# A change to a kernel

A Trainium2 kernel in raw Bass. Each change is traced through the code before it is run; then its result is given, and at the end why.

## The inputs

From the reference program:

~~~python
D_MODEL = 1024
BATCH = 1
SEQ = 256
DEPTH = 2
DEC_BATCH = 8
DEC_SEQ = 1
PAST_LEN = 256
PAGE_SIZE = 128
D_MIX = D_MODEL
HEAD_DIM = 64
GROUP_W = D_MIX // 4
C_A = GROUP_W
CONV_A_W = 31
H_B = GROUP_W // HEAD_DIM
DV_B = HEAD_DIM
DK_B = HEAD_DIM // 2
GLA_RANK = 16
GLA_TAU = 16.0
GLA_CHUNK = 64
C_C = GROUP_W
CONV_C_W = 3
H_D = GROUP_W // HEAD_DIM
DH_D = HEAD_DIM
Q_BLOCK = 128
FORGET_BIAS_INIT = 3.0
D_FF = ((8 * D_MODEL // 3 + 127) // 128) * 128
EPS = 1e-6
NEG_INF = -1e30
OFF_A = 0
N_A = 2 * C_A
OFF_B = OFF_A + N_A
N_B = 2 * H_B * DK_B + 2 * H_B * DV_B + GLA_RANK
OFF_C = OFF_B + N_B
N_C = 3 * C_C
OFF_D = OFF_C + N_C
N_D = 3 * H_D * DH_D + H_D
N_IN = OFF_D + N_D
kernel_name = 'hymba_style_conformer_gla_shortconv_fox_decoder_step'
F32 = jnp.float32
~~~

The reference program's inputs, by name, type and shape:

~~~text
x_prompt: float32 [1, 256, 1024]
x_sample: float32 [8, 1, 1024]
state_conv_a: float32 [2, 8, 30, 256]
state_gla: float32 [2, 8, 4, 32, 64]
state_conv_c: float32 [2, 8, 2, 256]
cache_k: float32 [2, 20, 128, 4, 64]
cache_v: float32 [2, 20, 128, 4, 64]
cache_logf: float32 [2, 20, 128, 4]
page_table: int32 [8, 2]
ffn1_pre_g: float32 [2, 1024]
ffn1_post_g: float32 [2, 1024]
ffn1_w_gate: float32 [2, 1024, 2816]
ffn1_w_up: float32 [2, 1024, 2816]
ffn1_w_down: float32 [2, 2816, 1024]
mix_pre_g: float32 [2, 1024]
mix_post_g: float32 [2, 1024]
w_in: float32 [2, 1024, 2836]
w_out: float32 [2, 1024, 1024]
a_conv_w: float32 [2, 31, 256]
a_conv_b: float32 [2, 256]
a_ln_g: float32 [2, 256]
a_ln_b: float32 [2, 256]
b_gate_w2: float32 [2, 16, 128]
b_gate_b: float32 [2, 128]
b_out_norm_g: float32 [2, 256]
c_conv_w: float32 [2, 3, 256]
d_forget_b: float32 [2, 4]
ffn2_pre_g: float32 [2, 1024]
ffn2_post_g: float32 [2, 1024]
ffn2_w_gate: float32 [2, 1024, 2816]
ffn2_w_up: float32 [2, 1024, 2816]
ffn2_w_down: float32 [2, 2816, 1024]
~~~

## The kernel

This version passes the check below. Parts that the changes do not touch are left out, as marked.

~~~python
from contextlib import ExitStack
import concourse.bass as bass
from concourse import mybir
F32 = mybir.dt.float32
F32R = mybir.dt.float32r
I32 = mybir.dt.int32
ALU = mybir.AluOpType
ACT = mybir.ActivationFunctionType
AX = mybir.AxisListType
P = 128
L = 2
D = 1024
TP, TD = 256, 8
NT = TP + TD
KD = D // P
FF = 2816
KF = FF // P
NPOOL, PAGE, NPAGES = 20, 128, 2
EPS = 1e-6
LN_HALF = -0.6931471805599453
TAPS_A, TAPS_C = 31, 3
H = 4
# ... lines 23 to 31 stand in the diff
UNITS = 168
GROUP = 3
LEAD = 3
DN_TILES = [8, 8, 6]
PAR = {}
_at = 0
for _n, _w in (("pre", 24), ("post", 24), ("acw", 62), ("acb", 2), ("alg", 2), ("alb", 2), ("ba", 1),
               ("bng", 2), ("ccw", 6), ("bf", 1), ("wa2", P)):
    PAR[_n] = _at
    _at += _w
NPAR = _at
# ... lines 43 to 50 left out
YB, YC, YD, YA = 0, 2, 4, 6
PATTERN = {"gu0": 4, "dn0": 12, "in": 24, "out": 8, "gu1": 4, "dn1": 12}
PAST = 16 * (3 + TD * NPAGES)
STORES = 12
# ... lines 55 to 61 stand in the diff
        "hg_hi": 8, "h_sq": 8, "h_acc": 9, "hg_ready": 8, "y_acc": 1, "y_sum": 1, "stored": 3}
def decoder_kernel(nc, ins, outs, per, tally):
    with ExitStack() as ctx:
        def sb(name, shape, dt=F32, scope=ctx):
            return scope.enter_context(nc.sbuf_tensor(name, shape, dt))
        resid = sb("resid", [P, KD, NT])
        hg_hi = sb("hg_hi", [P, KD, NT], F32R)
        hg_lo = sb("hg_lo", [P, KD, NT], F32R)
        yg = sb("yg", [P, KD, NT])
        ymix = yg
        raw = sb("raw", [P, RING, COLS])
        w_hi = sb("w_hi", [P, RING, COLS], F32R)
        w_lo = sb("w_lo", [P, RING, COLS], F32R)
        par_all = sb("par_all", [P, L, NPAR])
        par = sb("par", [P, NPAR])
# ... lines 77 to 87 left out
        with ExitStack() as scope:
            act_hi = sb("act_hi", [P, KF, NT], F32R, scope)
            act_lo = sb("act_lo", [P, KF, NT], F32R, scope)
            gate_s = sb("gate_s", [P, 2, NT], F32, scope)
# ... lines 92 to 98 stand in the diff
        lvf = lv[:, :, :].rearrange("p a b -> p (a b)")
        o_sq = lvf[:, 0:2 * NT].rearrange("p (a b) -> p a b", a=2)
# ... lines 101 to 140 left out
        ub = [ctx.enter_context(nc.psum_tensor(f"ub{i}", [P, 512], F32)) for i in range(2)]
        quad = ctx.enter_context(nc.psum_tensor("quad", [P, H * 512], F32))
        ub += [quad[:, h * 512:(h + 1) * 512] for h in range(2)]
        mb = [quad[:, h * 512:(h + 1) * 512] for h in range(2, 4)]
        mb += [ctx.enter_context(nc.psum_tensor(f"mb{i}", [P, 512], F32)) for i in range(6, 8)]
# ... lines 146 to 150 left out
        S = {n: ctx.enter_context(nc.semaphore(n)) for n in per}
# ... lines 152 to 158 left out
        def sig(name, times=1, n=1):
            tally[name] = tally.get(name, 0) + n * times
            return S[name], n
        def at(l, name, k):
            assert not isinstance(k, int) or k + INIT.get(name, 0) > 0, (name, k)
            return S[name], l * per[name] + k + INIT.get(name, 0)
        def const(name, cols, part=P):
            return con[0:part, CON[name]:CON[name] + cols]
# ... lines 167 to 172 stand in the diff
            def turn(i, reps):
                for s in range(pattern):
                    idx, ph, row = i * pattern + s + LEAD, phase, l
                    if reps == 1 and idx >= n:
                        ph, idx = ORDER[(ORDER.index(phase) + 1) % len(ORDER)], idx - n
                        row = l + 1 if phase == "dn1" else l
# ... lines 179 to 194 stand in the diff
                with eng.Fori(int(peel_first), turns - 1) as i:
                    turn(i, turns - 1 - peel_first)
            turn(turns - 1, 1)
        def pooled(phase, idx):
            return phase == "in" and idx in POOLED
        def pool_count(idx):
# ... lines 201 to 211 stand in the diff
                return
            if lead["phase"] in ("in", "out") and pooled(*turn_before(lead)):
                eng.wait_ge(*at(lead["layer"], "rest_half", pool_count(turn_before(lead)[1])))
            else:
                eng.wait_ge(S["split_done"], lead["number"] + 1)
            row = lead["row"] if isinstance(lead["row"], int) else eng.snap(lead["row"])
            eng.dma_start(raw[:, lead["slot"], 0:lead["width"]],
                          lead["weights"][bass.ds(row, 1), :, 0:lead["width"]].rearrange("a p c -> p (a c)"))\
               .then_inc(landed[lead["slot"]], 16)
        def round_unit(eng, lead, reps):
            if lead is None:
                return
# ... lines 224 to 230 stand in the diff
            if pooled(lead["phase"], lead["index"]):
                return
            w, slot = lead["width"], lead["slot"]
            eng.wait_ge(S["hi_ready"], lead["number"] + 1)
            eng.tensor_tensor(w_lo[:, slot, 0:w], raw[:, slot, 0:w], w_hi[:, slot, 0:w].bitcast(F32), ALU.subtract)\
               .then_inc(*sig("split_done", reps, 1 + pooled_just_before(lead)))
        def rest_halves(eng, l, n):
            eng.wait_ge(S["hi_ready"], l * UNITS + PHASES["in"][0] + n + 1)
            for half in range(2):
                part = slice(half * COLS // 2, (half + 1) * COLS // 2)
                eng.tensor_tensor(w_lo[:, n % RING, part], raw[:, n % RING, part], w_hi[:, n % RING, part].bitcast(F32), ALU.subtract)\
# ... lines 242 to 253 stand in the diff
                if ready:
                    ready(k0 + k)
                a_hi, a_lo = (w[:, slot, k * P:(k + 1) * P] for w in (w_hi, w_lo))
# ... lines 257 to 263 stand in the diff
            for k in range(KD):
                for s in range(GROUP):
                    m = widths[s]
                    if k == 0:
                        eng.wait_ge(S["split_done"], l * UNITS + PHASES[phase][0] + s + 1 + RING)
                    if s == 0:
                        eng.wait_ge(*at(l, ready, count + k + 1))
# ... lines 271 to 274 left out
                    mm = eng.matmul(out, a_lo, x_hi[:, k, :], start=False, stop=k == KD - 1)
# ... lines 276 to 279 left out
        def _(sp):
# ... lines 281 to 311 left out
            def load_values(l, e):
                page = page_row(l, e)
                if e % 8 == 0:
                    sp.wait_ge(*at(l, "d_dsc", e // 8 + 1))
                sp.dma_start(pages[:, e, :], ins["cache_v"][bass.ds(page, 1)].rearrange("a p c -> p (a c)"))\
                  .then_inc(*sig("values_in0" if e < 8 else "values_in1", n=16))
            def store(l, name, src, **kw):
                dst = outs[name][bass.ds(l, 1)]
# ... lines 320 to 326 stand in the diff
                if part == 1:
                    sp.wait_ge(*at(l, "a_in", 2))
                    store(l, "sa", a_dec[:, :, :, :].rearrange("p c b t -> p (c b t)"))
                    sp.dma_start(outs["pa"][bass.ds(l, 1)].rearrange("a p c t -> p (a c) t"), a_pad[:, :, TP:TP + TAPS_A - 1])\
                      .then_inc(*sig("stored", n=16))
                if part == 2:
                    sp.wait_ge(*at(l, "b_S", 3))
                    for h in range(H):
                        store(l, f"pb{h}", state[h * DK:(h + 1) * DK, 3, h * DV:(h + 1) * DV])
                if part == 3:
                    sp.wait_ge(*at(l, "c_z1", 3))
# ... lines 338 to 340 left out
            def mix(l, n):
                if n == 13:
                    sp.wait_ge(*at(l, "d_lf", 2))
                    store(l, "pf", lf[::32, 0:TP])
                    sp.dma_start(outs["sf"][bass.ds(l, 1)].rearrange("a (h b) o -> h (a b o)", h=H), lf[::32, TP:NT])\
                      .then_inc(*sig("stored", n=16))
                if n == 16:
                    sp.wait_ge(*at(l, "stored", 32))
                    for b in range(TD):
                        sp.dma_start(lfn[row_of(b):row_of(b) + H, :], outs["sf"][bass.ds(l, 1)].rearrange("a (h b) o -> b h (a o)", h=H)[b],
                                     allow_slow_non_contiguous=True).then_inc(*sig("lfn_in", n=16))
                if 15 <= n < 23:
                    for e in (2 * (n - 15), 2 * (n - 15) + 1):
                        load_values(l, e)
            for l in range(L):
                for phase in ORDER:
                    def turn(i, s, reps, lead):
# ... lines 358 to 374 left out
        def _(pe):
            def feed_forward(l, q):
# ... lines 377 to 384 left out
                if l == 0 and q == 0:
                    for s in range(GROUP):
                        pe.wait_ge(S["split_done"], s + 1 + RING)
                        multiply_unit(pe, ub[s][:, 0:NT], s, hg_hi, hg_lo, KD, 0, True, True, 1,
                                      ready=(lambda k: pe.wait_ge(S["hg_ready"], k + 1)) if s == 0 else None)
# ... lines 390 to 399 left out
                def down(i, s, reps):
                    n, part = i * 4 + s // 3, s % 3
# ... lines 402 to 404 left out
                    multiply_unit(pe, ub[s // 3 % 2][:, 0:NT], s % RING, act_hi, act_lo, DN_TILES[part], 8 * part,
                                  part == 0, part == 2, reps,
                                  ready=(lambda k: pe.wait_ge(*at(l, "act_lo", f * 22 + k + 1))) if s < 3 and reps == 1 else None)
# ... lines 408 to 421 left out
            def after(l, **counts):
                pe.wait_ge(setup, 16 * 3)
                for name, k in counts.items():
                    pe.wait_ge(*at(l, name, k))
            def rows(i):
# ... lines 427 to 433 stand in the diff
                    k_in, q_in = qk[:, i % 2, 1, :], qk[:, i % 2, 0, :]
                if i >= 1:
                    after(l, b_msk=i)
                for c in range(4):
                    for h in range(H):
                        r, col = slice(DK * h, DK * (h + 1)), h * 512 + c // 2 * CH
                        mm = pe.matmul(quad[rows(c % 2), col:col + CH], k_in[r, c * CH:(c + 1) * CH], q_in[r, c * CH:(c + 1) * CH],
                                       start=True, stop=True)
                mm.then_inc(*sig("b_sc"))
            def transposes(bank, src, name):
                for g in range(2):
                    for j in range(2):
# ... lines 446 to 452 stand in the diff
                    mm = pe.transpose(mb[3][:, g * P:(g + 1) * P], qk[:, 1, 1, g * P:(g + 1) * P], ident)
                mm.then_inc(*sig("b_kdT"))
            def gla_updates(l):
                after(l, b_vx=2 * TD, b_msk=7)
                for j in range(2):
                    mm = pe.matmul(mb[0][:, :], const("hvt", P * 2)[:, j * P:(j + 1) * P], v_diag[:, j * TD:(j + 1) * TD, :], start=j == 0, stop=j == 1)
                mm.then_inc(*sig("b_vb"))
                after(l, b_vt=1, b_kdt=1, b_msk=7)
                for c in range(4):
                    mm = pe.matmul((ub[2], mb[1])[c % 2][:, (c // 2) * TP:(c // 2 + 1) * TP], kdt[rows(c % 2), c // 2, :], vtok[rows(c % 2), c // 2, :],
                                   start=True, stop=True)
                mm.then_inc(*sig("b_kv"))
            def gla_outputs(l, half):
                if half == 0:
                    after(l, b_S=3, b_kvd=TD, b_msk=7, b_qe=1)
                for c in ((1, 0), (3, 2))[half]:
                    for j in range(2):
# ... lines 470 to 472 left out
                        for i in range(2):
                            h = 2 * j + i
                            mm = pe.matmul(out[rows(i), :], vtok[rows(c % 2), c // 2, h * DV:(h + 1) * DV],
# ... lines 476 to 478 left out
            def gla_decode(l):
                after(l, b_prod=TD)
                for b in range(TD):
                    for i in range(2):
                        mm = pe.matmul(mb[2][rows(i), 2 * b:2 * b + 2], st_tmp[:, b, :], const("hv", H * DV)[:, i * DV::2 * DV], start=True, stop=True)
                mm.then_inc(*sig("b_od"))
            def gla_norm(l):
                after(l, b_osq=1)
                for j in range(2):
                    mm = pe.matmul(mb[j][:, 0:NT], blk, o_sq[:, j, :], start=True, stop=True)
                mm.then_inc(*sig("b_gn"))
            def conv_sum(l):
                after(l, a_tap=2 * TAPS_A, a_db=1, d_sm=4)
                for c in range(2):
                    mm = pe.matmul(ub[2][:, 0:NT], ones, ymix[:, YA + c, :], start=c == 0, stop=c == 1)
                mm.then_inc(*sig("a_sum"))
            def conv_var(l):
                after(l, a_sq=1, d_pt=3)
                for c in range(2):
                    mm = pe.matmul(ub[3][:, 0:NT], ones, a_sqr[:, c, :], start=c == 0, stop=c == 1)
# ... lines 499 to 505 stand in the diff
                                  start=True, stop=False)
                    for h in range(H):
                        row = slice(32 * h, 32 * h + 1)
                        mm = pe.matmul(fox_bank[h][:, cols], ones[row, :], cf[row, 0:n], start=False, stop=True)
                        if q0:
                            mm.then_inc(*sig("d_sc"))
            def fox_transposes(l, h):
# ... lines 513 to 515 left out
                for i in range(3):
                    mm = pe.transpose(turned_bank[h][:, i * P:(i + 1) * P], sm[:, h, i * P:(i + 1) * P], ident)
                mm.then_inc(*sig("d_pT"))
            def fox_outputs(l):
                after(l, d_pt=4, d_vt=1, d_dt=1)
                for h in range(H):
                    out = mb[2][rows(h % 2), h // 2 * TP:(h // 2 + 1) * TP]
                    pe.matmul(out, vtok[:, 0, h * DV:(h + 1) * DV], smT[:, h, 0:TP], start=True, stop=False)
                    mm = pe.matmul(out[:, P:TP], vtok[:, 1, h * DV:(h + 1) * DV], smT[:, h, TP:3 * P], start=False, stop=True)
                mm.then_inc(*sig("d_o"))
            def decode_scores(l, u):
                after(l, d_qd=4, keys_in=256, b_kdt=1)
                for j in range(2):
                    for v in range(4):
                        at_q = (j * TD + 4 * u + v) * 32
                        mm = pe.matmul(mb[3][32 * v:32 * v + 32, 0:TP], qd[:, at_q:at_q + 32],
# ... lines 532 to 537 left out
            def decode_back(l):
                after(l, d_dp=1)
                for g in range(NPAGES):
                    mm = pe.transpose(mb[3][:, g * P:(g + 1) * P], sd[:, g * PAGE:(g + 1) * PAGE], ident)
                mm.then_inc(*sig("d_dpT"))
            def decode_spread(l):
                after(l, d_dp=2, d_vt=1)
                for j in range(2):
                    mm = pe.matmul(mb[2][:, TD * j:TD * (j + 1)], const("heads", 2 * P)[:, j * P:(j + 1) * P], p_new[:, :], start=True, stop=True)
                mm.then_inc(*sig("d_dpn"))
            def decode_outputs(l, u):
                after(l, d_ptd=1, **{f"values_in{u}": 128})
                for g in range(NPAGES):
                    for v in range(4):
                        mm = pe.matmul(mb[3][32 * v:32 * v + 32, u * TP:(u + 1) * TP], ptd[:, g, 32 * v:32 * v + 32],
                                       pages[:, (4 * u + v) * NPAGES + g, :], start=g == 0, stop=g == 1)
                mm.then_inc(*sig("d_dpv"))
            def decode_gather(l):
                after(l, d_dall=1)
                for j in range(2):
                    for u in range(2):
                        mm = pe.matmul(mb[3][:, TD * j:TD * (j + 1)], d_all[:, u, j * P:(j + 1) * P], const("dec", TD), start=u == 0, stop=u == 1)
                mm.then_inc(*sig("d_dg"))
# ... lines 561 to 567 stand in the diff
                    gla_tokens(l)
                if n == 13:
                    gla_updates(l)
                if n == 14:
                    decode_scores(l, 0)
                    decode_scores(l, 1)
                if n == 15:
                    gla_outputs(l, 1)
                if n == 17:
                    decode_new(l)
                    gla_norm(l)
                if n == 18:
# ... lines 580 to 586 stand in the diff
                    decode_spread(l)
                    decode_outputs(l, 0)
                if n == 22:
                    decode_outputs(l, 1)
                    for h in range(H):
                        fox_transposes(l, h)
                if n == 23:
                    conv_var(l)
                    decode_gather(l)
                    fox_outputs(l)
            def mix_inside(l, n):
                if n == 15:
                    gla_outputs(l, 0)
                if n == 16:
                    gla_decode(l)
                if n == 18:
                    fox_scores(l, 0)
            def mixer(l):
# ... lines 605 to 620 stand in the diff
                for n in range(GROUP, KD):
                    pe.wait_ge(S["split_done"], l * UNITS + PHASES["out"][0] + n + 1 + RING)
                    if n >= 4:
                        pe.wait_ge(*at(l, "y_scaled", 8 + n - 3))
                    multiply_unit(pe, ub[n % 4][:, 0:NT], n % RING, ym_hi, ym_lo, KD, 0, True, True, 1)
# ... lines 626 to 634 left out
        def _(act):
# ... lines 636 to 699 left out
            def after(l, **counts):
                for name, k in counts.items():
                    act.wait_ge(*at(l, name, k))
# ... lines 703 to 710 left out
            def level_decays(l, i):
                after(l, b_D=2 * i if i < 7 else 13)
                if i >= 3:
                    after(l, b_kt=i - 2)
                act.activation(lv[:, 2 + i % 2, :], lv[:, i % 2, :], ACT.Exp, scale=1 / GLA_TAU).then_inc(*sig("b_E"))
            def mix(l, n):
                if n == 3:
# ... lines 718 to 727 stand in the diff
                    act.activation(eb[:, :], bc[:, :], ACT.Exp, scale=1 / GLA_TAU).then_inc(*sig("b_eb"))
                    level_decays(l, 1)
                if 6 <= n <= 11:
# ... lines 731 to 742 stand in the diff
                               .then_inc(*sig("b_vx"))
                if n == 13:
                    after(l, b_vT=1)
                    act.activation(vtok[:, :, :].rearrange("p a b -> p (a b)"), mb[2][:, :], ACT.Copy).then_inc(*sig("b_vt"))
                    after(l, b_kdT=1)
                    act.activation(kdt[:, :, :].rearrange("p a b -> p (a b)"), mb[3][:, 0:TP], ACT.Copy).then_inc(*sig("b_kdt"))
                    after(l, past=PAST)
                    for b in range(TD):
                        act.activation(st[:, b, :], st[:, b, :], ACT.Copy, scale=eb[:, TP + b:TP + b + 1]).then_inc(*sig("b_sde"))
                if n == 14:
# ... lines 753 to 759 stand in the diff
                            act.activation(spots[rows(i)], proj[rows(i), DQ + j, TP:NT].rearrange("p (u v) -> p u v", u=2), ACT.Copy)\
                               .then_inc(*sig("d_qd"))
                    after(l, b_sd=1)
                    for b in range(TD):
                        act.activation(st_tmp[:, b, :], st[:, b, :], ACT.Copy, scale=proj[:, BQ, TP + b:TP + b + 1]).then_inc(*sig("b_prod"))
                if n == 16:
                    after(l, b_o=1)
                    o = ymix[:, YB:YB + 2, 0:TP].rearrange("p j (g c t) -> p j g c t", g=2, c=2)
                    for c in range(2):
                        act.activation(o[:, :, :, c, :].rearrange("p j g t -> p g j t"), mb[c][:, 0:TP].rearrange("p (g j t) -> p g j t", g=2, j=2),
                                       ACT.Copy).then_inc(*sig("b_og"))
# ... lines 771 to 823 left out
            def round_mixed(l, first):
                after(l, **{YB: dict(b_y=1), YA: dict(a_y=2), YD: dict(d_y=1, d_dy=1), YC: dict(c_y=1, c_y1=1)}[first])
                for k in (first, first + 1):
                    act.activation(ym_hi[:, k, :], ymix[:, k, :], ACT.Copy).then_inc(*sig("ym_hi"))
            def probabilities(l, h):
                after(l, d_pT=h + 1)
                act.activation(smT[:, h, :], turned_bank[h][:, 0:3 * P], ACT.Copy).then_inc(*sig("d_pt"))
            def mixer(l):
                def inp(i, s, reps, lead):
                    if s >= 1:
# ... lines 834 to 840 stand in the diff
                    if n == 0:
# ... lines 842 to 848 stand in the diff
            act.wait_ge(started, 5)
            def first_rounded(k):
                act.wait_ge(x_in[k // 4], 16 * (1 + (k < 4)))
                act.activation(hg_hi[:, k, :], resid[:, k, :], ACT.Copy, scale=gain0[:, k:k + 1]).then_inc(S["hg_hi"], 1)
# ... lines 853 to 874 left out
        def _(dve):
# ... lines 876 to 926 left out
            def after(l, **counts):
                for name, k in counts.items():
                    dve.wait_ge(*at(l, name, k))
# ... lines 930 to 933 left out
            def level_exponents(l, i):
# ... lines 935 to 937 left out
                if i == 7:
                    b, out = (t.rearrange("p (n m) -> p n m", m=CH) for t in (bc[:, 0:TP], out))
                    dve.tensor_tensor(out, b[:, :, CH - 1:CH].to_broadcast([P, TP // CH, CH]), b, ALU.subtract).then_inc(*sig("b_D"))
# ... lines 941 to 943 left out
                mid = b[:, :, 0, m - 1:m].to_broadcast([P, TP // (2 * m), m])
# ... lines 945 to 951 stand in the diff
                dve.tensor_tensor(qk[:, i % 2, first:, :], proj[:, BQ + first:BK + 1, 0:TP],
                                  lv[:, 2 + i % 2, :].unsqueeze(1).to_broadcast([P, 2 - first, TP]), ALU.mult).then_inc(*sig("b_kt"))
            def level_mask(l, i):
# ... lines 955 to 958 left out
                if i == 0:
                    dve.tensor_tensor(out, found, mask, ALU.mult).then_inc(*sig("b_msk"))
# ... lines 961 to 976 left out
                            dve.scalar_tensor_tensor(out, x, w, early if t <= EARLY_TAPS else late, ALU.mult, ALU.add).then_inc(*sig("a_tap"))
            def mix(l, n):
                if n == 4:
# ... lines 980 to 982 left out
                    dve.tensor_tensor_scan(bc[:, 0:TP], const("rst", TP), la[:, 0:TP], 0.0, ALU.mult, ALU.add).then_inc(*sig("b_bc"))
                    dve.tensor_copy(bc[:, TP:NT], la[:, TP:NT]).then_inc(*sig("b_bc"))
                    after(l, b_bc=2)
# ... lines 986 to 989 left out
                    level_keys(l, n - 4)
# ... lines 991 to 997 stand in the diff
                    dve.tensor_tensor(lf[:, :], lf[:, :], lft[:, :], ALU.subtract).then_inc(*sig("d_lf"))
                if n == 9:
                    after(l, d_lf=2)
                    dve.tensor_tensor_scan(cf[:, 0:TP], const("ones", TP, FGW), lf[:, 0:TP], 0.0, ALU.mult, ALU.add).then_inc(*sig("d_cf"))
                if n == 10:
# ... lines 1003 to 1009 stand in the diff
                       .then_inc(*sig("a_in"))
                if n == 13:
                    after(l, b_eb=1)
                    dve.tensor_tensor(qe[:, :], proj[:, BQ, 0:TP], eb[:, 0:TP], ALU.mult).then_inc(*sig("b_qe"))
                if n == 14:
                    after(l, b_kv=1)
                    for c in range(2):
                        dve.tensor_tensor(state[:, c::2, :], (ub[2], mb[1])[c][:, :].rearrange("p (g v) -> p g v", g=2),
                                          const("hv", H * DV).unsqueeze(1).to_broadcast([P, 2, H * DV]), ALU.mult).then_inc(*sig("b_kvm"))
                    after(l, b_kvm=2)
                    for c in range(1, 4):
                        if c > 1:
                            after(l, b_S=c - 1)
                        dve.scalar_tensor_tensor(state[:, c, :], state[:, c - 1, :], eb[:, (c + 1) * CH - 1:(c + 1) * CH], state[:, c, :],
                                                 ALU.mult, ALU.add).then_inc(*sig("b_S"))
# ... lines 1025 to 1031 stand in the diff
                        r = slice(CH * i, CH * (i + 1))
                        dve.tensor_tensor(spots[r, 0, i, :, :, :], proj[r, DQ:DQ + 2, TP:NT].rearrange("p j (u v) -> p j u v", u=2),
                                          proj[r, DKK:DKK + 2, TP:NT].rearrange("p j (u v) -> p j u v", u=2), ALU.mult).then_inc(*sig("d_pm"))
                if n == 17:
                    after(l, past=PAST, lfn_in=128)
                    dve.tensor_tensor_scan(tail[:, :], const("ones", TP), lfp[:, :], 0.0, ALU.mult, ALU.add).then_inc(*sig("d_ct"))
                    after(l, d_ct=1)
                    dve.tensor_tensor(dstat[:, 0:1], tail[:, TP - 1:TP], lfn[:, :], ALU.add).then_inc(*sig("d_ct"))
# ... lines 1040 to 1051 left out
                    dve.tensor_reduce(ymix[:, YA:YA + 2, TP:NT], a_prod[:, :, :, :], AX.X, ALU.add).then_inc(*sig("a_dr"))
# ... lines 1053 to 1062 left out
                if n == 20:
# ... lines 1064 to 1071 left out
                    dve.tensor_tensor(ymix[:, YB:YB + 2, :], ymix[:, YB:YB + 2, :], o_rs[:, :, :], ALU.mult).then_inc(*sig("b_y"))
                if n == 21:
                    short_conv(l, 0)
                if n == 22:
                    after(l, a_sum=1)
# ... lines 1077 to 1083 stand in the diff
                    rest_mixed(l, YB)
                    after(l, d_dpv=2)
# ... lines 1086 to 1097 left out
            def behind(l, n):
                if n in TAPS:
                    conv_taps(l, *TAPS[n])
                if n == 21:
                    for h in range(H):
                        after(l, d_ex=2 * h + 2)
                        dve.reciprocal(stats[:, 2, h::H], stats[:, 1, h::H]).then_inc(*sig("d_ri"))
                        after(l, d_ri=h + 1)
                        for b, part in ((0, slice(0, P)), (1, slice(P, 3 * P))):
                            dve.tensor_scalar(sm[:, h, part], sm[:, h, part], stats[:, 2, b * H + h:b * H + h + 1], None, ALU.mult).then_inc(*sig("d_pn"))
# ... lines 1108 to 1114 stand in the diff
                after(l, **{name: 3})
                done = ("c_t", "c_t1")[c]
                for t in range(TAPS_C):
# ... lines 1118 to 1120 left out
                        else:
                            dve.scalar_tensor_tensor(y_t, z_t1, w[t], y_t, ALU.mult, ALU.add).then_inc(*sig(done))
# ... lines 1123 to 1129 stand in the diff
                    dve.wait_ge(*at(l, "ym_hi", k + 1))
                    dve.tensor_tensor(ym_lo[:, k, :], ymix[:, k, :], ym_hi[:, k, :].bitcast(F32), ALU.subtract)\
                       .then_inc(*sig("ym_ready"))
            def biased(l, h):
                after(l, d_sc=h + 1)
                dve.scalar_tensor_tensor(sm[:, h, :], fox_bank[h][:, 0:3 * P], DV ** -0.5, const("tri", 3 * P), ALU.mult, ALU.add).then_inc(*sig("d_sm"))
            def mixer(l):
                def evacuate(n):
                    m = IN_WIDTH[n]
                    dve.wait_ge(S["unit_done"], l * UNITS + PHASES["in"][0] + n + 1 + RING)
                    dve.tensor_tensor(proj[0:m, n, :], unit_bank(n)[0:m, 0:NT], rs_h[0:m, :], ALU.mult).then_inc(*sig("proj"))
                def inp(i, s, reps, lead):
                    if s <= GROUP:
                        rest_unit(dve, lead, reps)
                    if s == 1:
                        dve.wait_ge(*at(l, "rh_ready", 4))
                    if s == 12:
# ... lines 1147 to 1159 stand in the diff
                boundary(l, 1)
            dve.memset(sm[:, 0, :], 1.0).then_inc(started, 1)
# ... lines 1162 to 1164 left out
            for k in range(KD):
                if k == 4:
                    rest_unit(dve, first_unit(0), 0)
                dve.wait_ge(S["hg_hi"], k + 1)
# ... lines 1169 to 1227 left out
            def after(l, **counts):
                for name, k in counts.items():
                    pool.wait_ge(*at(l, name, k))
# ... lines 1231 to 1279 left out
    sb = r["sb"].reshape(L, H, DK, TD, DV).transpose(0, 3, 1, 2, 4)
# ... lines 1281 to 1289 left out
LAST = {"hg_hi": 8, "h_sq": 8, "h_acc": 9, "hg_ready": 8, "z_ready": KD - LAST_TILES, "h_ready": KD - LAST_TILES, "hi_ready": LEAD, "split_done": LEAD}
PERS = {
    "past": 304, "keys_in": 256, "stored": 192, "lfn_in": 128, "values_in0": 128, "values_in1": 128, "unit_done":
    168, "h_sum": 3, "y_sum": 3, "b_z": 1, "b_sc": 7, "b_vT": 1, "b_kdT": 1, "b_vb": 1, "b_kv": 1, "d_dsc": 2,
    "b_o": 1, "b_od": 1, "d_new": 1, "d_qd": 4, "d_dpn": 1, "d_dg": 1, "d_dall": 1, "d_sc": 4, "d_vT": 1, "b_gn": 1, "d_dpT": 1, "d_dpv": 2,
    "a_sum": 1, "d_pT": 4, "a_var": 1, "d_o": 1, "hi_ready": 168, "rh_ready": 6, "silu_ready": 44, "act_hi": 44,
    "y_sq": 24, "y_scaled": 24, "ry_ready": 6, "hg_hi": 24, "h_sq": 24, "b_qs": 1, "b_sp": 3, "b_eb": 1, "b_E":
# ... lines 1297 to 1304 stand in the diff
    "d_pm": 2, "c_z": 3, "c_t": 6, "c_y": 1
}
# ... lines 1307 to 1309 left out
def kernel(**inputs):
# ... lines 1311 to 1316 left out
    for f in (0, 1):
        gate, up = (packed(g[f"ffn{f + 1}_w_{n}"], KD, KF) for n in ("gate", "up"))
        gu = np.stack([gate, up], 1).reshape(L * 44, P, COLS)
        a[f"w_gu{f}"] = np.concatenate([gu, np.zeros((LEAD, P, COLS), f32)])
        dn = packed(g[f"ffn{f + 1}_w_down"], KF, KD)
        dn = np.concatenate([dn, np.zeros((L * KD, P, 2 * P), f32)], 2)
        a[f"w_dn{f}"] = np.ascontiguousarray(dn.reshape(L * KD, P, 3, COLS).transpose(0, 2, 1, 3)).reshape(L * 24, P, COLS)
    order = {YA: 0, YB: 2, YC: 4, YD: 6}
    rows = [order[t - t % 2] + t % 2 for t in range(KD)]
# ... lines 1326 to 1343 stand in the diff
    a["w_in"] = win.reshape(L * 24, P, COLS)
    def tiles(x):
        return x.reshape(L, -1, P).transpose(2, 0, 1)
    par = np.zeros((P, L, NPAR), f32)
    def put(name, x, off=0):
        par[0:x.shape[0], :, PAR[name] + off:PAR[name] + off + x.shape[2]] = x
    put("pre", tiles(g["mix_pre_g"]), 0)
# ... lines 1351 to 1353 left out
    put("post", tiles(g["mix_post_g"]), 8)
    put("post", tiles(g["ffn2_post_g"]), 16)
    put("acw", g["a_conv_w"].reshape(L, TAPS_A, 2, P).transpose(3, 0, 2, 1).reshape(P, L, 62))
    put("acb", tiles(g["a_conv_b"]))
    put("alg", tiles(g["a_ln_g"]))
    put("alb", tiles(g["a_ln_b"]))
    put("ba", tiles(g["b_gate_b"]))
# ... lines 1361 to 1367 stand in the diff
    def const(name, x):
        con[0:x.shape[0], CON[name]:CON[name] + x.shape[1]] = x
# ... lines 1370 to 1396 left out
~~~

## The check

Each version is built for the chip and then run in the instruction-level simulator with its race detector on. The run must end, and the outputs must be finite and agree with the reference within bounds. A version can fail by a data race, a semaphore race, a deadlock, NaN or inf, wrong values, a read of memory that it has not written, or a refusal by the build. The simulator fills memory that was never written with NaN and refuses most reads of bytes that still belong to an earlier tile.

## Change 1, to the kernel above

~~~diff
--- before.py
+++ after.py
@@ -23,9 +23,11 @@
 DK, DV, CH = 32, 64, 64
 GLA_TAU = 16.0
 COLS = KD * P
-ALR, FG, BQ, BK, AG, BG, AV, BV, DQ, DKK, DVV, CC, CX, CB = 0, 1, 2, 3, 4, 6, 8, 10, 12, 14, 16, 18, 19, 22
-IN_WIDTH = [16, 97] + [P] * 22
+ALR, FG, BQ, BK, AG, BG, AV, BV, DQ, DKK, DVV, CC, CX, CB = 0, 0, 1, 2, 3, 5, 7, 9, 11, 13, 15, 17, 18, 21
+IN_UNITS = 23
 FGW = 97
+ALR_ROWS = 17
+IN_WIDTH = [FGW] + [P] * (IN_UNITS - 1)
 RING = 4
 PHASES = {"gu0": (0, 44), "dn0": (44, 24), "in": (68, 24), "out": (92, 8), "gu1": (100, 44), "dn1": (144, 24)}
 ORDER = list(PHASES)
@@ -55,7 +57,7 @@
 WARM = 8
 LAST_TILES = 5
 FIRST_WARM = 11
-POOLED = tuple(range(14, 24))
+POOLED = tuple(range(14, 23))
 TAPS = {11: (0, 3), 12: (3, 7), 13: (7, 11), 15: (11, 17), 16: (17, 23), 17: (23, 27), 18: (27, 29), 19: (29, 31)}
 EARLY_TAPS = 3
 INIT = {"split_done": RING, "unit_done": RING, "gu_read": 4, "y_scaled": 2, "silu_ready": 2, "act_ready": 2, "act_lo": 2,
@@ -92,7 +94,7 @@
             up_s = sb("up_s", [P, 2, NT], F32, scope)
             silu_s = sb("silu_s", [P, 2, NT], F32, scope)
             act_s = sb("act_s", [P, 2, NT], F32, scope)
-        proj = sb("proj", [P, 24, NT])
+        proj = sb("proj", [P, IN_UNITS, NT])
         ym_hi = sb("ym_hi", [P, KD, NT], F32R)
         ym_lo = sb("ym_lo", [P, KD, NT], F32R)
         lv = sb("lv", [P, 6, TP])
@@ -167,6 +169,16 @@
         ident, ones, blk = const("ident", P), const("ones", P), const("blk", P)
         def tile_of(tiles, n):
             return tiles[:, n, :] if isinstance(n, int) else tiles[:, bass.ds(n, 1), :].rearrange("p a c -> p (a c)")
+        def no_unit(phase, idx):
+            return phase == "in" and idx == IN_UNITS
+        def counted(phase, idx):
+            return 2 if phase == "in" and idx == IN_UNITS - 1 else 1
+        def empty_turns(layer, phase, slot):
+            if slot != IN_UNITS % RING:
+                return 0
+            return layer + (phase in ("out", "gu1", "dn1"))
+        def parts_of(s):
+            return (s,) if s <= 18 else (19, 20) if s == 19 else (s + 1,)
         def steps(eng, phase, l, body, pattern=4, peel_first=False):
             first, n = PHASES[phase]
             turns = n // pattern
@@ -179,16 +191,16 @@
                     width = DN_TILES[(s + LEAD) % 3] * P if ph.startswith("dn") else COLS
                     if ph.startswith("dn") and ph != phase:
                         width = DN_TILES[idx % 3] * P
+                    if row == L or no_unit(ph, idx):
+                        body(i, s, reps, None)
+                        continue
                     if ph == "in":
                         width = KD * IN_WIDTH[idx]
-                    if row == L:
-                        body(i, s, reps, None)
-                        continue
                     body(i, s, reps, dict(
                         index=idx, phase=ph, layer=row,
                         weights=ins["w_" + ph], row=row * PHASES[ph][1] + idx, width=width,
                         slot=(s + LEAD) % RING, number=l * UNITS + first + i * pattern + s + LEAD,
-                        turn=l * (UNITS // RING) + first // RING + i * (pattern // RING) + (s + LEAD) // RING))
+                        turn=l * (UNITS // RING) + first // RING + i * (pattern // RING) + (s + LEAD) // RING - empty_turns(row, ph, (s + LEAD) % RING)))
             if peel_first:
                 turn(0, 1)
             if turns > 1 + peel_first:
@@ -201,11 +213,12 @@
             return 2 * POOLED.index(idx) + 2
         def turn_before(lead):
             if lead["phase"] == "out" and lead["index"] < RING:
-                return "in", lead["index"] + PHASES["in"][1] - RING
+                back = lead["index"] + PHASES["in"][1] - RING
+                return "in", back if back < IN_UNITS else back - RING
             return lead["phase"], lead["index"] - RING
         def pooled_just_before(lead):
             if lead["phase"] == "out":
-                return len(POOLED) if lead["index"] == 0 else 0
+                return len(POOLED) + PHASES["in"][1] - IN_UNITS if lead["index"] == 0 else 0
             return 0
         def load_unit(eng, lead, reps):
             if lead is None:
@@ -224,7 +237,7 @@
             w, slot = lead["width"], lead["slot"]
             eng.wait_ge(landed[slot], (lead["turn"] + 1) * 16)
             eng.wait_ge(S["unit_done"], lead["number"] + 1)
-            eng.activation(w_hi[:, slot, 0:w], raw[:, slot, 0:w], ACT.Copy).then_inc(*sig("hi_ready", reps))
+            eng.activation(w_hi[:, slot, 0:w], raw[:, slot, 0:w], ACT.Copy).then_inc(*sig("hi_ready", reps, counted(lead["phase"], lead["index"])))
         def rest_unit(eng, lead, reps):
             if lead is None:
                 return
@@ -242,12 +255,13 @@
                    .then_inc(*sig("rest_half"))
         def fourth_unit(l, phase):
             first = PHASES[phase][0]
-            return dict(index=3, phase=phase, layer=l, width=COLS, slot=3, number=l * UNITS + first + 3, turn=l * (UNITS // RING) + first // RING)
+            return dict(index=3, phase=phase, layer=l, width=COLS, slot=3, number=l * UNITS + first + 3,
+                        turn=l * (UNITS // RING) + first // RING - empty_turns(l, phase, 3))
         def final(l, q):
             return q == 2 and l == L - 1
         def first_unit(s):
             return dict(index=s, phase="gu0", layer=0, weights=ins["w_gu0"], row=s, width=COLS, slot=s, number=s, turn=0)
-        def multiply_unit(eng, out, slot, x_hi, x_lo, tiles, k0, first, last, reps, ready=None, inside=None):
+        def multiply_unit(eng, out, slot, x_hi, x_lo, tiles, k0, first, last, reps, ready=None, inside=None, count=1):
             for k in range(tiles):
                 if inside and k == tiles // 2:
                     inside()
@@ -257,7 +271,7 @@
                 eng.matmul(out, a_hi, x_hi[:, k0 + k, :], start=(first and k == 0), stop=False)
                 eng.matmul(out, a_hi, x_lo[:, k0 + k, :], start=False, stop=False)
                 mm = eng.matmul(out, a_lo, x_hi[:, k0 + k, :], start=False, stop=(last and k == tiles - 1))
-            mm.then_inc(*sig("unit_done", reps))
+            mm.then_inc(*sig("unit_done", reps, count))
         def unit_bank(n):
             return ub[n if n < 4 else n % 2]
         def multiply_first(eng, l, phase, x_hi, x_lo, banks, widths, ready, count):
@@ -320,7 +334,7 @@
                 sp.dma_start(dst.rearrange("a p c -> p (a c)"), src, **kw).then_inc(*sig("stored", n=16))
             def store_states(l, part):
                 if part == 0:
-                    sp.wait_ge(*at(l, "proj", 18))
+                    sp.wait_ge(*at(l, "proj", 17))
                     store(l, "kv", proj[:, DKK:DKK + 4, :].rearrange("p a b -> p (a b)"))
                     sp.wait_ge(*at(l, "b_sd", 1))
                     store(l, "sb", st[:, :, :].rearrange("p a b -> p (a b)"))
@@ -427,7 +441,7 @@
                 return slice(CH * i, CH * (i + 1))
             def gla_level(l, i):
                 if i == 0:
-                    after(l, b_qs=1, proj=4)
+                    after(l, b_qs=1, proj=3)
                     k_in, q_in = proj[:, BK, :], proj[:, BQ, :]
                 else:
                     after(l, b_kt=i)
@@ -446,7 +460,7 @@
                         mm = pe.transpose(bank[:, (2 * g + j) * P:(2 * g + j + 1) * P], src[:, j, g * P:(g + 1) * P], ident)
                 mm.then_inc(*sig(name))
             def gla_tokens(l):
-                after(l, proj=12)
+                after(l, proj=11)
                 transposes(mb[2], proj[:, BV:BV + 2, :], "b_vT")
                 after(l, b_kt=7)
                 for g in range(2):
@@ -499,7 +513,7 @@
                 mm.then_inc(*sig("a_var"))
             def fox_scores(l, part):
                 if part == 0:
-                    after(l, d_cf=2, proj=16, b_rs=2)
+                    after(l, d_cf=2, proj=15, b_rs=2)
                 for cols, q0, n in (((slice(0, P), 0, P), (slice(P, 3 * P), P, TP))[part],):
                     for h in range(H):
                         pe.matmul(fox_bank[h][:, cols], proj[rows(h % 2), DQ + h // 2, q0:q0 + P], proj[rows(h % 2), DKK + h // 2, 0:n],
@@ -561,7 +575,7 @@
             def mix(l, n):
                 if n == 3:
                     after(l, proj=1)
-                    pe.matmul(mb[2][:, 0:NT], par[0:16, PAR["wa2"]:PAR["wa2"] + P], proj[0:16, ALR, :], start=True, stop=True).then_inc(*sig("b_z"))
+                    pe.matmul(mb[2][:, 0:NT], par[0:ALR_ROWS, PAR["wa2"]:PAR["wa2"] + P], proj[0:ALR_ROWS, ALR, :], start=True, stop=True).then_inc(*sig("b_z"))
                 if 5 <= n <= 11:
                     gla_level(l, n - 5)
                 if n == 12:
@@ -580,7 +594,7 @@
                     fox_scores(l, 1)
                 if n == 20:
                     decode_back(l)
-                    after(l, proj=18, d_sm=4)
+                    after(l, proj=17, d_sm=4)
                     transposes(mb[2], proj[:, DVV:DVV + 2, :], "d_vT")
                 if n == 21:
                     conv_sum(l)
@@ -605,16 +619,17 @@
                 multiply_first(pe, l, "in", hg_hi, hg_lo, ub, IN_WIDTH, "hg_ready", 0)
                 pe.wait_ge(*at(l, "h_acc", 9))
                 pe.matmul(NORM, ones, h_acc[:, :], start=True, stop=True).then_inc(*sig("h_sum"))
-                for n in range(GROUP, 24):
+                for n in range(GROUP, IN_UNITS):
                     if pooled("in", n):
                         pe.wait_ge(*at(l, "rest_half", pool_count(n)))
                     else:
                         pe.wait_ge(S["split_done"], l * UNITS + PHASES["in"][0] + n + 1 + RING)
                     if n >= 4:
                         pe.wait_ge(*at(l, "proj", {4: 1, 5: 2}.get(n, n - 1)))
-                    multiply_unit(pe, unit_bank(n)[:, 0:NT], n % RING, hg_hi, hg_lo, KD, 0, True, True, 1, inside=lambda: mix_inside(l, n))
-                    mix(l, n)
-                pe.wait_ge(*at(l, "proj", 24))
+                    multiply_unit(pe, unit_bank(n)[:, 0:NT], n % RING, hg_hi, hg_lo, KD, 0, True, True, 1, inside=lambda: mix_inside(l, n), count=counted("in", n))
+                    for part in parts_of(n):
+                        mix(l, part)
+                pe.wait_ge(*at(l, "proj", IN_UNITS))
                 pe.wait_ge(*at(l, "d_pt", 4))
                 pe.wait_ge(*at(l, "a_cen", 2))
                 multiply_first(pe, l, "out", ym_hi, ym_lo, ub, [P] * GROUP, "ym_ready", 0)
@@ -718,10 +733,10 @@
                     after(l, b_z=1)
                     softplus(l, soft[:, :], mb[2][:, 0:NT], par[:, PAR["ba"]:PAR["ba"] + 1], "b_sp")
                 if n == 6:
-                    after(l, proj=2)
+                    after(l, proj=1)
                     softplus(l, lft[:, :], proj[0:FGW, FG, :], par[0:FGW, PAR["bf"]:PAR["bf"] + 1], "d_sp")
                 if n == 3:
-                    after(l, proj=3)
+                    after(l, proj=2)
                     act.activation(proj[:, BQ, :], proj[:, BQ, :], ACT.Copy, scale=DK ** -0.5).then_inc(*sig("b_qs"))
                 if n == 5:
                     after(l, b_bc=2)
@@ -731,12 +746,12 @@
                     level_decays(l, n - 4)
                 if n == 8:
                     act.preload_act_table(ACT.Sigmoid)
-                    after(l, proj=8)
+                    after(l, proj=7)
                     act.activation(proj[:, AG:AG + 2, :], proj[:, AG:AG + 2, :], ACT.Sigmoid).then_inc(*sig("a_sg"))
                     act.activation(sg[:, :, :], proj[:, BG:BG + 2, :], ACT.Sigmoid).then_inc(*sig("b_sg"))
                     act.preload_act_table_set("natural_log_exp_and_others")
                 if n == 12:
-                    after(l, proj=12)
+                    after(l, proj=11)
                     for j in range(2):
                         for b in range(TD):
                             act.activation(v_diag[:, j * TD + b, :], const("lvm", CH), ACT.Copy, scale=proj[:, BV + j, TP + b:TP + b + 1])\
@@ -753,7 +768,7 @@
                     after(l, b_vb=1)
                     for b in range(TD):
                         act.activation(st_tmp[:, b, :], mb[0][:, b * DV:(b + 1) * DV], ACT.Copy, scale=proj[:, BK, TP + b:TP + b + 1]).then_inc(*sig("b_kvd"))
-                    after(l, proj=14)
+                    after(l, proj=13)
                     for j in range(2):
                         for i in range(2):
                             spots = qd[:, 258 * j + i:258 * j + i + 264].rearrange("p (u x) -> p u x", u=2)[:, :, 0:128:32]
@@ -834,7 +849,8 @@
                         round_unit(act, lead, reps)
                     if s == 1:
                         input_norm(l, 1)
-                    mix(l, s)
+                    for part in parts_of(s):
+                        mix(l, part)
                 steps(act, "in", l, inp, 24)
                 def outp(i, n, reps, lead):
                     round_unit(act, lead, reps)
@@ -842,7 +858,6 @@
                         act.preload_act_table_set("natural_log_exp_and_others")
                     act.wait_ge(S["unit_done"], l * UNITS + PHASES["out"][0] + n + 1 + RING)
                     output_tile(l, 1, n, ub[n % 4], n % 2, reps)
-                mix(l, 24)
                 steps(act, "out", l, outp, 8)
                 boundary(l, 1)
             act.preload_act_table_set("natural_log_exp_and_others")
@@ -945,7 +960,7 @@
                 dve.tensor_tensor(out[:, :, 0, :], mid, b[:, :, 0, :], ALU.subtract).then_inc(*sig("b_D"))
                 dve.tensor_tensor(out[:, :, 1, :], b[:, :, 1, :], mid, ALU.subtract).then_inc(*sig("b_D"))
             def level_keys(l, i):
-                after(l, b_E=i, proj=4, b_qs=1)
+                after(l, b_E=i, proj=3, b_qs=1)
                 if i >= 3:
                     after(l, b_sc=i - 1)
                 first = 0 if i < 7 else 1
@@ -991,7 +1006,7 @@
                 if 5 <= n <= 10:
                     level_exponents(l, n - 3)
                 if n == 7:
-                    after(l, d_sp=3, proj=2)
+                    after(l, d_sp=3, proj=1)
                     dve.tensor_scalar(lf[:, :], proj[0:FGW, FG, :], par[0:FGW, PAR["bf"]:PAR["bf"] + 1], 0.0, ALU.add, ALU.min).then_inc(*sig("d_lf"))
                 if n == 8:
                     after(l, d_lf=1)
@@ -1003,7 +1018,7 @@
                     after(l, d_cf=1)
                     dve.tensor_scalar(cf[:, 0:TP], cf[:, 0:TP], -8.0, None, ALU.mult).then_inc(*sig("d_cf"))
                 if n == 11:
-                    after(l, a_sg=1, a_z=1, proj=10)
+                    after(l, a_sg=1, a_z=1, proj=9)
                     dve.tensor_tensor(a_pad[:, :, TAPS_A - 1:], proj[:, AV:AV + 2, 0:TP], proj[:, AG:AG + 2, 0:TP], ALU.mult).then_inc(*sig("a_in"))
                     after(l, past=PAST)
                     dve.tensor_tensor(a_dec[:, :, :, TAPS_A - 1], proj[:, AV:AV + 2, TP:NT], proj[:, AG:AG + 2, TP:NT], ALU.mult)\
@@ -1025,7 +1040,7 @@
                     after(l, b_kvd=TD, b_sde=TD)
                     dve.tensor_tensor(st[:, :, :], st[:, :, :], st_tmp[:, :, :], ALU.add).then_inc(*sig("b_sd"))
                 if n == 16:
-                    after(l, proj=16)
+                    after(l, proj=15)
                     dve.wait_ge(zeroed, 1)
                     spots = pm[:, :].rearrange("p (v x u j i) -> p x i j u v", v=4, x=4, u=2, j=2)
                     for i in range(2):
@@ -1077,7 +1092,7 @@
                     for c in range(2):
                         dve.scalar_tensor_tensor(ymix[:, YA + c, :], ub[2][:, 0:NT], -1.0 / 256, ymix[:, YA + c, :], ALU.mult, ALU.add)\
                            .then_inc(*sig("a_cen"))
-                    after(l, d_dpn=1, proj=18)
+                    after(l, d_dpn=1, proj=17)
                     dve.tensor_tensor(d_tmp[:, :].rearrange("p (j b) -> p j b", j=2), mb[2][:, 0:2 * TD].rearrange("p (j b) -> p j b", j=2),
                                       proj[:, DVV:DVV + 2, TP:NT], ALU.mult).then_inc(*sig("d_dt"))
                     short_conv(l, 1)
@@ -1108,7 +1123,7 @@
             def short_conv(l, c):
                 z, y, name = z_pad[:, c, :], ymix[:, YC + c, :], ("c_z", "c_z1")[c]
                 w = [par[:, PAR["ccw"] + c * TAPS_C + t:PAR["ccw"] + c * TAPS_C + t + 1] for t in range(TAPS_C)]
-                after(l, b_y=1, proj=20 + 2 * c)
+                after(l, b_y=1, proj=19 + 2 * c)
                 dve.memset(z[:, 0:2], 0.0).then_inc(*sig(name))
                 dve.tensor_tensor(z[:, 2:], proj[:, CC + 2 * c, 0:TP], proj[:, CX + 2 * c, 0:TP], ALU.mult).then_inc(*sig(name))
                 dve.tensor_tensor(z_dec[:, c, :, 2], proj[:, CC + 2 * c, TP:NT], proj[:, CX + 2 * c, TP:NT], ALU.mult).then_inc(*sig(name))
@@ -1123,7 +1138,7 @@
                     after(l, **{done: 2 * t + 2})
             def short_gate(l, c):
                 y = ymix[:, YC + c, :]
-                after(l, proj=23 + c)
+                after(l, proj=22 + c)
                 dve.tensor_tensor(y, y, proj[:, CB + c, :], ALU.mult).then_inc(*sig(("c_y", "c_y1")[c]))
             def rest_mixed(l, first):
                 for k in (first, first + 1):
@@ -1147,13 +1162,13 @@
                         after(l, b_sc=7, b_msk=6)
                     if s >= 1:
                         evacuate(s - 1)
-                    mix(l, s)
+                    for part in parts_of(s):
+                        mix(l, part)
                     if s > GROUP:
                         rest_unit(dve, lead, reps)
-                    behind(l, s)
+                    for part in parts_of(s):
+                        behind(l, part)
                 steps(dve, "in", l, inp, 24)
-                evacuate(23)
-                mix(l, 24)
                 for first in (YC, YD, YA):
                     rest_mixed(l, first)
                 steps(dve, "out", l, lambda i, s, reps, lead: rest_unit(dve, lead, reps), 8)
@@ -1297,8 +1312,8 @@
     7, "d_sp": 3, "a_sg": 1, "b_sg": 1, "b_vt": 1, "b_kdt": 1, "b_og": 3, "b_osq": 1,
     "d_dex": 1, "d_vt": 1, "d_ptd": 1, "b_rs": 4, "d_ex": 8, "ym_hi": 8, "a_sq": 1, "d_pt": 4, "a_rsd": 2,
     "d_y": 1, "a_y": 2, "split_done": 168, "par_ready": 1, "gu_read": 88, "z_ready": 24, "h_ready": 24,
-    "hg_ready": 24, "proj": 24, "b_la": 2, "b_bc": 2, "b_D": 13, "b_kt": 7, "b_msk": 7, "d_lf": 2, "d_cf": 2,
-    "a_tap": 62, "rest_half": 20, "b_kvm": 2, "b_S": 3, "b_kvd": 8, "b_prod": 8, "d_ct": 3, "a_dr": 1, "a_db": 1,
+    "hg_ready": 24, "proj": 23, "b_la": 2, "b_bc": 2, "b_D": 13, "b_kt": 7, "b_msk": 7, "d_lf": 2, "d_cf": 2,
+    "a_tap": 62, "rest_half": 18, "b_kvm": 2, "b_S": 3, "b_kvd": 8, "b_prod": 8, "d_ct": 3, "a_dr": 1, "a_db": 1,
     "d_ds": 2, "d_dmx": 1, "d_sm": 4, "d_dri": 1, "d_dp": 2, "d_mx": 2, "b_t": 2, "b_y": 1, "d_ri": 4, "d_pn": 8, "ym_ready": 8, "a_cen": 2, "a_nrm": 1, "c_z1": 3, "c_t1": 6, "c_y1": 1, "d_dt": 1, "d_dy": 1,
     "act_ready": 44, "act_lo": 44, "y_acc": 24, "h_acc": 27, "a_z": 1, "b_qe": 1,
     "a_in": 2, "b_vx": 16, "b_sde": 8, "b_gs": 1, "b_sd": 1, "a_dp": 2,
@@ -1326,18 +1341,19 @@
     a["w_out"] = packed(g["w_out"].reshape(L, KD, P, D)[:, rows].reshape(L, D, D), KD, KD)
     w = g["w_in"]
     off_b, off_c, off_d = 512, 512 + 784, 512 + 784 + 768
-    at = {ALR: off_b + 768, FG: off_d + 768, BQ: off_b, BK: off_b + 128, AV: 0, AV + 1: 128, AG: 256, AG + 1: 384,
+    at = {BQ: off_b, BK: off_b + 128, AV: 0, AV + 1: 128, AG: 256, AG + 1: 384,
           BG: off_b + 512, BG + 1: off_b + 640, BV: off_b + 256, BV + 1: off_b + 384}
     for i in range(6):
         at[DQ + i] = off_d + i * P
     for c in range(2):
         at[CB + c], at[CC + 2 * c], at[CX + 2 * c] = (off_c + (2 * i + c) * P for i in range(3))
     win = np.zeros((L, 24, P, COLS), f32)
-    for n in range(24):
+    for n in range(IN_UNITS):
         m = IN_WIDTH[n]
         cols = np.zeros((L, D, m), f32)
         if n == FG:
-            cols[:, :, ::32] = w[:, :, at[n]:at[n] + H]
+            cols[:, :, ::32] = w[:, :, off_d + 768:off_d + 768 + H]
+            cols[:, :, 1:ALR_ROWS] = w[:, :, off_b + 768:off_b + 784]
         else:
             cols = w[:, :, at[n]:at[n] + m]
         win[:, n, :, 0:KD * m] = cols.reshape(L, KD, P, m).transpose(0, 2, 1, 3).reshape(L, P, KD * m)
@@ -1361,7 +1377,7 @@
     put("bng", tiles(g["b_out_norm_g"]))
     put("ccw", g["c_conv_w"].reshape(L, TAPS_C, 2, P).transpose(3, 0, 2, 1).reshape(P, L, 6))
     par[0:FGW:32, :, PAR["bf"]] = g["d_forget_b"].T
-    put("wa2", g["b_gate_w2"].transpose(1, 0, 2))
+    par[1:ALR_ROWS, :, PAR["wa2"]:PAR["wa2"] + P] = g["b_gate_w2"].transpose(1, 0, 2)
     a["par"] = par
     a["gain0"] = np.ascontiguousarray(tiles(g["ffn1_pre_g"])[:, 0])
     con = np.zeros((P, NCON), f32)
~~~

### Trace

1. The hunks, in order.
- Constants: ALR and FG share index 0 and all later indices drop by one; IN_UNITS 23, ALR_ROWS 17, IN_WIDTH [97]+22×[128].
- POOLED: 14..22.
- `proj`: 23 tiles.
- Helpers `no_unit`, `counted`, `empty_turns`, `parts_of`; `steps` gives lead None for in-unit 23 and corrects `turn`.
- `turn_before`, `pooled_just_before`; `hi_ready` and `unit_done` counts; `fourth_unit` turn.
- `proj` waits down by one: SP store, `gla_level`, `gla_tokens`, `fox_scores`, `decode_back`'s step, and in ACT and DVE.
- PE b_z matmul: 17 rows. The PE loop ends at 22, with mixer parts remapped.
- ACT and DVE: `mix(l, 24)` and `evacuate(23)` move or go.
- PERS: proj 23, rest_half 18.
- Host packing of w_in and wa2.

2. Merged unit 0. Host columns `::32` are 0, 32, 64, 96 and `1:ALR_ROWS` are 1..16, so they are disjoint. The product is 97 rows, evacuated by `proj[0:m, 0, :]` with m=97. The b_z matmul reads rows 0..16; row 0 holds a forget logit, and `wa2` row 0 stays zero from `np.zeros`. Both operands start at partition 0 and both were written. Gate rows 1..16 also pass through softplus into `lf`, but the printed stores read only `lf[::32]`. The arithmetic matches the old one.

3. Counts around the absent unit, layer 0. Unit 22 has number 90. `hi_ready` goes from 90 to 92 at its rounding, and out unit 0 (number 92) rest-waits for 93, so the sequence continues. `unit_done` starts at 4 and goes from 94 to 96 after unit 22.
- Out 1 waits for 94, which is units through in 21, the last holder of slot 1.
- Out 2 waits for 95, met only by unit 22, the holder of slot 2.
- Out 3 waits for 96, while slot 3 was last used by in 19.
For `split_done`, the old jump at out 0 was 1+10 and the new one is 1+9+1, both 11.

4. Does a load into slot 3 wait on the right reader? For out 3, `back` = 23, not below 23, so 19 is returned; 19 is pooled, and pool_count(19) is 2·5+2 = 12. Slot 3 loses one load per layer, and `empty_turns` subtracts `layer`, plus one in out, gu1 and dn1. A wrap from dn1 to gu0 passes row l+1 and, its units being in slots 0 to 2, subtracts nothing. The `landed` turns agree. In a Fori the index is symbolic, but `no_unit` tests the phase first, and the in phase has one unrolled turn.

5. Schedule parts. `parts_of(19)` is (19, 20); s=20..23 gives 21..24. PE's last unit is 22, running part 23; ACT and DVE reach part 24 at s=23. DVE runs `evacuate(22)` at s=23 before that part. `short_conv(l, 0)`, part 21 at s=20, needs proj 19, given by evacuate(18) at s=19. `short_conv(l, 1)` at s=21 needs 21, given by evacuate(20) at the head of s=21. No cycle appears in the printed lines; Pool's body is left out.

6. Renumbered waits as data waits. BQ=1 needs proj 2; BK=2 needs 3; AG+1 and BG+1 end at 8, while ACT's part 8 waits 7: AG=5,6 and BG=7,8.
```
BG, AV = 7, 9; after(l, proj=7)
```
Is `sg` reading an unevacuated unit? The old indices were AG=6,7 and BG=8,9, but the old order lists `ALR, FG, BQ, BK, AG, BG, AV, BV` against `0, 1, 2, 3, 4, 6, 8, 10`, so the new values are AG=3, BG=5, AV=7, BV=9. BG+1 is 6, and proj 7 covers it; the 5 and 7 above were misread. AV+1=8 takes proj 9; BV+1=10 takes 11; DQ=11,12 takes 13; DKK+1=14 takes 15; DVV+1=16 takes 17. As data waits all are right.

7. Those waits may also have protected PSUM. `ub` entries 2 and 3 are `quad[:, 0:512]` and `quad[:, 512:1024]`. `unit_bank(n)` is `ub[n]` for n<4, so unit 3 still accumulates in `ub[3]`, columns 512..775 of `quad`, and is read out by DVE in `evacuate(3)`, which raises proj to 4. `gla_level(l, 0)` writes
```
quad[rows(c % 2), col:col + CH]   col = h * 512 + c // 2 * CH
```
For h=1 this is columns 512..639 on both 64-row halves, with `start=True`: the same bytes as unit 3's result. Its guard was `proj=4` and is now `after(l, b_qs=1, proj=3)`.

8. Does anything else order `evacuate(3)` before that write? PE reaches it at mix(5). Earlier PE waits:
- n=4 takes proj 1; n=5 takes proj 2; proj 5 comes only at n=6, after mix(5).
- `split_done` for unit 5 is produced by DVE at s=2, since the lead is s+3. Unit 6's split is at s=3, and `evacuate(3)` is at s=4.
- `b_qs` comes from ACT part 3, which waits proj=2 and follows its b_z work; ACT's rounding at s=3 (unit 6) waits `unit_done` for unit 2 only.
- The `b_msk` wait applies only for i≥1, and `mix_inside` does nothing at 5.
The value proj 3 is reached by `evacuate(2)` at DVE s=3. PE may then start level 0 while DVE has yet to read, or is reading, `ub[3]`. Program order on PE puts units 4 and 5 in between, but that delay is not an ordering against DVE. Softplus and a few ACT lines are left out; the b_qs chain as printed carries no proj 4.

9. Consequence. A PE write and a DVE read touch the same bank and quadrants with no edge. The Trainium skill's PSUM page says accesses by two engines to one bank and quadrant must be guarded by semaphores by bank, and that a collision is an error rather than a stall. Unit 2 in `ub[2]` remains covered by proj 3, so only the h=1 bank is exposed.

10. Other moved bank uses. Unit 4 reuses `ub[0]` after proj 1, unit 5 `ub[1]` after 2, unit 6 `ub[0]` after 5, which is unit 4. `out` starts after proj 23. `conv_sum` in `ub[2]` waits `d_sm=4`. These close.

11. Forecast: packing, counts and ring turns hold. The lowered `proj` wait in `gla_level` drops the order between evacuating unit 3 from `ub[3]` and the first score matmuls into that bank. This is missing on every schedule, in the first layer, so the race detector should report it first, even if timing happens to leave the values right.

Verdict before the run: it fails with a data race (chance of passing: 8 in 100).

### Result

The version failed with a data race.

~~~text
PsumBankConflict: PSUM bank conflict (core 0): PE WRITE(quad) and the earlier DVE READ(quad) both use PSUM bank 3, partitions 0-31, and nothing orders them: the earlier instruction is DVE instruction #160 and engine PE is only synchronized with DVE instructions through #159.
Prior Instruction I-11615 : DVE TensorTensor wait:S[unit_done]>=76 out=[dt.float32@proj_set+792:[[6072, 128], [1, 264]]] in=[dt.float32@quad_set+512:[[2048, 128], [1, 264]], dt.float32@rs_h_set:[[264, 128], [1, 264]]] op=AluOpType.mult  update:S[proj]++1
Current Instruction I-3371 :  PE Matmult out=[dt.float32@quad_set+512:[[2048, 64], [1, 64]]] in=[dt.float32@proj_set+194568:[[6072, 32], [1, 64]], dt.float32@proj_set+194832:[[6072, 32], [1, 64]]] start_tensor_calc=True stop_tensor_calc=True tile_size=(32, 64) tile_position=(32, 0) 
~~~

## Trying a fix

Steps 7 to 9 found this. The message's DVE TensorTensor, waiting for unit_done 76, is layer 0's `evacuate(3)`; its proj increment brings the count to 4. The PE Matmult at quad offset 512 is `gla_level(l, 0)`, h=1, which waits only for `proj=3`; PE knows DVE through #159, not #160.

~~~diff
--- before.py
+++ after.py
@@ -442,5 +442,5 @@
             def gla_level(l, i):
                 if i == 0:
-                    after(l, b_qs=1, proj=3)
+                    after(l, b_qs=1, proj=4)
                     k_in, q_in = proj[:, BK, :], proj[:, BQ, :]
                 else:
~~~

Count 4 comes only from `evacuate(3)`, so PE writes bank 3 after DVE's read, in both layers. DVE runs it at s=4 and needs only unit 3, which PE finishes before part 5, so no wait cycle arises. `level_keys` keeps 3, because it waits for data alone. Counts and space stay as they are. The remaining risk is a second fault in left-out bank choices or Pool lines, or in the merged parts near the end of the in phase. Chance of passing: 87 in 100.

The patched version passed the check.

The run confirms that waiting for count 4 closes the race and that no second fault shows in the simulator; the patched version was not run on a chip. The patch cures the fault. It gives up letting h=0, in bank 2, start before that read; a wait ahead of the first h=1 matmul would also do. The try's "waits only for `proj=3`" is false: `after` also takes `b_qs=1` and `setup`.

## Why change 1 failed

The rule that decides the case is the message's own: accesses by two engines to the same partitions of one PSUM bank need an order between them; by the Trainium skill's PSUM page the unit is the bank and the 32-partition quadrant. The page says that a collision raises `PSUM_COLLISION` and that colliding reads mostly return wrong data. Before the change, `proj=4` was both the data wait and the bank's release. A chip would be harmed if DVE lags far enough for its read to meet or follow the write; that timing was not run.

The trace in hindsight. The forecast was right. Steps 7 and 8 decided it: the lowered wait no longer covers `evacuate(3)`, and the printed waits before mix(5) supply nothing else.

Step 6 is false where it shows `BG, AV = 7, 9`, a line that is not in the code, and where it says "AG=5,6 and BG=7,8" and "end at 8". The tuple gives AG=3 and BG=5, so AG+1 is 4 and BG+1 is 6. Its statement that the old indices were "AG=6,7 and BG=8,9" is false too: the old tuple gives AG=4 and BG=6, so 4,5 and 6,7. The step itself then corrects the new values, and its conclusion about proj 7 holds.

Step 8 admits that parts of ACT are left out; the message's "only synchronized with DVE instructions through #159" settles that doubt. The patched version differs from the failing one only in this wait, so the packing, ring turns and counts of steps 2 to 5 pass in the simulator.

To carry over. When renumbering lowers a semaphore count, check besides the operands it guards which PSUM bank and quadrants the waiting instruction touches, and whether the old count also ordered it after another engine's last access there.
